# A change to a kernel

A Trainium2 kernel in Tile. Each change is traced through the code before it is run; then its result is given, and at the end why.

## The inputs

From the reference program:

~~~python
D_MODEL = 1024
BATCH = 1
SEQ = 512
DEPTH = 2
HEAD_DIM = 64
N_SLOTS = 8
DILATED_GROUPS = ((128, 1), (512, 4), (2048, 16))
N_GROUPS = len(DILATED_GROUPS)
HALF_SPAN = 64
BLK = 64
ATT_WIDTH = N_SLOTS * HEAD_DIM
QKV_WIDTH = N_GROUPS * 3 * ATT_WIDTH
ALIBI_MAX = 8.0
POOL_WINDOWS = (2, 4, 8, 16)
POOL_GROUP = 128
POOL_WIDTH = len(POOL_WINDOWS) * POOL_GROUP
IN_WIDTH = QKV_WIDTH + POOL_WIDTH + 2 * D_MODEL
D_FF = -(-8 * D_MODEL // (3 * 256)) * 256
ALPHA = (2 * DEPTH) ** 0.25
BETA = (8 * DEPTH) ** -0.25
LN_EPS = 1e-5
N_MOD = 6
kernel_name = "hybrid_dilated_attn_pool_deepnorm_adaln"
_drawn_inputs = setup_inputs
def setup_inputs(seed: int = 0) -> dict:
    key = jax.random.key(seed)
    ks = jax.random.split(key, 20)
    f32 = jnp.float32
    nrm = lambda k, shape, s: jax.random.normal(k, shape, f32) * s
    L = DEPTH
    return {
        "x": nrm(ks[0], (BATCH, SEQ, D_MODEL), 1.0),
        "c": nrm(ks[1], (BATCH, D_MODEL), 1.0),
        "w_ada": nrm(ks[2], (L, D_MODEL, N_MOD * D_MODEL), 0.2 * D_MODEL ** -0.5),
        "b_ada": nrm(ks[3], (L, N_MOD * D_MODEL), 0.01),
        "w_in": nrm(ks[4], (L, D_MODEL, IN_WIDTH), D_MODEL ** -0.5),
        "w_pool_mix": nrm(ks[5], (L, len(POOL_WINDOWS), POOL_GROUP, POOL_GROUP), POOL_GROUP ** -0.5),
        "pool_scale": 1.0 + nrm(ks[6], (L, POOL_WIDTH), 0.1),
        "w_att_out": nrm(ks[7], (L, ATT_WIDTH, D_MODEL), ATT_WIDTH ** -0.5),
        "w_pool_out": nrm(ks[8], (L, POOL_WIDTH, D_MODEL), POOL_WIDTH ** -0.5),
        "w_o": nrm(ks[9], (L, D_MODEL, D_MODEL), BETA * D_MODEL ** -0.5),
        "ln1_g": 1.0 + nrm(ks[10], (L, D_MODEL), 0.05),
        "ln1_b": nrm(ks[11], (L, D_MODEL), 0.02),
        "w_ffn_in": nrm(ks[12], (L, D_MODEL, 2 * D_FF), D_MODEL ** -0.5),
        "w_ffn_out": nrm(ks[13], (L, D_FF, D_MODEL), BETA * D_FF ** -0.5),
        "ln2_g": 1.0 + nrm(ks[14], (L, D_MODEL), 0.05),
        "ln2_b": nrm(ks[15], (L, D_MODEL), 0.02),
    }
def setup_inputs(seed=0):
    import zlib
    import numpy as np
    out = dict(_drawn_inputs(seed))
    spreads = {}
    factors = {'b_ada': 6.908}
    for name, (base, spread) in spreads.items():
        noise = np.random.default_rng([zlib.crc32(name.encode()), seed]).standard_normal(out[name].shape)
        drawn = base * np.exp(spread * noise) if base else spread * noise
        out[name] = __import__('jax').numpy.asarray(drawn.astype(out[name].dtype))
    for name, factor in factors.items():
        out[name] = (out[name] * factor).astype(out[name].dtype)
    return out
~~~

## The kernel

This version passes the check below.

~~~python
import math
from contextlib import ExitStack
import numpy as np
import concourse.bacc as bacc
import concourse.bass as bass
import concourse.tile as tile
from concourse import mybir
from concourse._compat import with_exitstack
from concourse.bass_utils import run_bass_kernel_spmd
F32 = mybir.dt.float32
F32R = mybir.dt.float32r
AF = mybir.ActivationFunctionType
ALU = mybir.AluOpType
D = 1024
S = 512
L = 2
HD = 64
NH = 8
NG = 3
RATES = (1, 4, 16)
SPAN = 64
ATT = NH * HD
WINDOWS = (2, 4, 8, 16)
DFF = 2816
P = 128
KD = D // P
KF = DFF // P
NT = S // P
ALPHA = (2 * L) ** 0.25
EPS = 1e-5
NEG = -1e30
NRES = 5
TAIL_MIX = "g0x8 g1 c0 g1x2 c0x4 g1x5 g2 c1 g2 c1x2 c0 c1 g2 c0 c1 g2x5 c0x2 c1 c2 c1 g3 c0 g3 c1 c2 g3 c2 hx2 g3 h c2 c1 c2 g3 c1 g3x2 h g3 c3x3 h nx2 c2 c3 h c2 c3 c2x2 nx5 c2 nx2 c3 n c3x3 nx2 c3"
TAIL_FFN = "g0 h g1 g0x3 h g0 c0 g2 c0 h c0 g1 h g1x3 g2 c0 c1 g2 c1 g3x2 c1 g2 c0 g2 c1 c0 hx2 c2 h g3 c0x2 g3x2 c0x2 h c2x2 nx2 c1x2 c2x2 nx2 c2 c1 c3 c1x2 c3x2 c1 c3 n c3 c2x3 n c2 nx3 c3 n c3x4 nx6"
TAIL_END = "g0x5 c0x2 g1x5 c0x2 c1x2 g2x5 c1x2 c2x2 e3 c2x2 c3x4"
NBR = 3
NW = 8
def slope(g, h):
    return 2.0 ** (-8.0 * (8 * g + h + 1) / 24.0)
class Net:
    def __init__(self, ctx, tc, a):
        self.tc = tc
        self.nc = tc.nc
        self.a = a
        pool = lambda name, bufs, **k: ctx.enter_context(tc.tile_pool(name=name, bufs=bufs, **k))
        self.cst = pool("cst", 1)
        self.sb = pool("sb", 1)
        self.ps = pool("ps", 1, space=bass.MemoryType.PSUM)
        self.dr = pool("dr", 1, space=bass.MemoryType.DRAM)
        self.n = 0
        self.plan = self.chunks()
        self.raws, self.ready = {}, {}
        self.pos = 0
        self.attn, self.ada, self.later = [], [], []
        self.gate = [[] for _ in range(2 * L)]
        self.scaled = set()
    def chunks(self):
        a, out = self.a, []
        res = lambda k: "w" if k < 4 else "g"
        for l in range(L):
            out += [(a["w_in"][l, k], res(k) if l == 0 else res(7 - k), -1) for k in range(KD)]
            out += [(a["w_in"][l, k], "w") for k in range(8, 12)]
            out += [(a["w_in"][l, k], "w") for k in range(36, 40)]
            out += [(a["w_in"][l, k], "w") for k in range(12, 36)]
            for m in range(8):
                if m % 2 == 0:
                    out.append((a["w_pool_out"][l, m // 2], "w"))
                out.append((a["w_in"][l, 48 + m], "w"))
            for m in range(8):
                if m % 2 == 0:
                    out.append((a["w_att_out"][l, m // 2], "w"))
                out.append((a["w_in"][l, 40 + m], "w"))
            out += [(a["w_o"][l, k], "w" if 3 <= k < 7 else "g", 2 * l) for k in range(KD)]
            out += [(a["w_ffn_in"][l, m], "w" if m < 4 or m >= 2 * NBR else "g", -1 if m < 2 * NBR else None) for m in range(2 * KF)]
            out += [(a["w_ffn_out"][l, k], res(k - KF + NRES) if k >= KF - NRES else "w", 2 * l + 1) for k in range(KF)]
        return out
    def prefetch(self, loads, splits, scales=None):
        n = len(self.plan)
        scales = max(splits, scales or splits)
        loads = max(loads, scales)
        info = lambda i: (self.plan[i] + (None,))[2]
        for i in range(min(n, self.pos + loads)):
            if i not in self.raws and i not in self.ready:
                self.raws[i] = self.chunk(self.plan[i][0])
        for i in range(min(n, self.pos + scales)):
            if i in self.raws and i not in self.scaled and info(i) is not None and info(i) >= 0:
                assert not self.ada
                self.scaled.add(i)
                self.nc.gpsimd.tensor_mul(self.raws[i], self.raws[i], self.gate[info(i)][0])
        for i in range(min(n, self.pos + splits)):
            if i not in self.ready:
                raw = self.raws.pop(i)
                if self.plan[i][1] == "w":
                    hi, lo = (self.t("w", [P, D], F32R, NW) for _ in range(2))
                else:
                    hi, lo = self.g([P, D], F32R), self.g([P, D], F32R)
                self.split(hi, lo, raw, info(i) == -1)
                self.ready[i] = (hi, lo)
    def weights(self, loads=7, splits=3):
        self.prefetch(max(loads, 1), max(splits, 1), loads - 1)
        w = self.ready[self.pos]
        self.ready[self.pos] = True
        self.pos += 1
        return w
    def defer(self, n, fn):
        self.later.append([n, fn])
    def slot(self):
        due, keep = [], []
        for e in self.later:
            e[0] -= 1
            (due if e[0] <= 0 else keep).append(e)
        self.later = keep
        for e in due:
            e[1]()
        self.attn = [g for g in self.attn if next(g, True) is None]
        while self.ada:
            if next(self.ada[0], True) is None:
                break
            self.ada.pop(0)
    def drain(self):
        while self.later or self.attn or self.ada:
            self.slot()
    def name(self, s):
        self.n += 1
        return f"{s}_{self.n}"
    def t(self, tag, shape, dt, bufs):
        return self.sb.tile(shape, dt, tag=tag, name=self.name(tag), bufs=bufs)
    def g(self, shape=(P, 2, S), dt=F32):
        return self.t("g", list(shape), dt, 23)
    def bank(self, tag="mm"):
        return self.ps.tile([P, S], F32, tag=tag, name=self.name(tag), bufs={"mm": 4, "s": 2, "pt": 2}[tag])
    def consts(self):
        nc, a = self.nc, self.a
        self.ident = self.cst.tile([P, P], F32, name="ident")
        self.eps = self.cst.tile([P, 1], F32, name="eps")
        self.silc = self.cst.tile([P, D], F32, name="silc")
        self.tab = self.cst.tile([P, 4, 256], F32, name="tab")
        self.qsc = self.cst.tile([P, 8], F32, name="qsc")
        self.edge = self.cst.tile([P, 4, 2, 8], F32, name="edge")
        self.bcol = self.cst.tile([P, L, 48], F32, name="bcol")
        self.pcol = self.cst.tile([P, L, 4], F32, name="pcol")
        self.mod = self.cst.tile([P, L, 48], F32, name="modc")
        one = self.cst.tile([P, P], F32, name="one")
        row = self.g([1, D])
        nc.vector.memset(self.eps, EPS)
        nc.vector.memset(one, 1.0)
        nc.scalar.dma_start(out=row, in_=a["c"])
        nc.gpsimd.dma_start(out=self.ident, in_=a["k_ident"])
        nc.gpsimd.dma_start(out=self.bcol, in_=a["b_col"])
        b1 = self.bcol[:, :, 0:32].rearrange("p l (k e) -> p l k e", e=2)[:, :, :, 1]
        for b in (b1, self.bcol[:, :, 32:48]):
            nc.gpsimd.tensor_scalar(b, b, 1.0, None, op0=ALU.add)
        nc.scalar.activation(row, row, AF.Silu)
        nc.scalar.activation(self.t("nm", [P, 1], F32, 4), self.eps, AF.Sqrt)
        self.one = one
        self.sbank = [self.bank() for _ in range(2)]
        for hf in range(2):
            nc.tensor.matmul(self.sbank[hf], lhsT=one[0:1], rhs=row[:, hf * S : hf * S + S], start=True, stop=True)
    def warm(self, n):
        for _ in range(n):
            self.nc.tensor.matmul(self.bank()[:, 0:P], lhsT=self.one, rhs=self.one, start=True, stop=True)
    def more_consts(self):
        nc, a = self.nc, self.a
        nc.gpsimd.dma_start(out=self.qsc, in_=a["k_qsc"])
        nc.gpsimd.dma_start(out=self.tab, in_=a["k_tab"])
        nc.gpsimd.dma_start(out=self.edge, in_=a["k_edge"])
        nc.gpsimd.dma_start(out=self.pcol, in_=a["p_col"])
    def chunk(self, src):
        raw = self.t("raw", [P, D], F32, 6)
        self.nc.sync.dma_start(out=raw, in_=src)
        return raw
    def split(self, dst_hi, dst_lo, src, pool=False):
        self.nc.scalar.copy(dst_hi, src)
        (self.nc.gpsimd if pool else self.nc.vector).tensor_sub(dst_lo, src, dst_hi.bitcast(F32))
    def ada_load(self, l, m):
        return self.chunk(self.a["w_ada"][l, m])
    def ada_part(self, l, m, raw):
        self.nc.vector.scalar_tensor_tensor(raw, raw, 1.0, self.silc, op0=ALU.mult, op1=ALU.mult, accum_out=self.mod[:, l, m : m + 1])
    def ada_bias(self, l, m, n):
        c = slice(m, m + n)
        self.nc.vector.tensor_add(self.mod[:, l, c], self.mod[:, l, c], self.bcol[:, l, c])
    def ada_run(self, lc, mc, lg, mg, out):
        nc = self.nc
        cols = [(lc, mc + i) for i in range(16)] if lc < L else []
        jobs = cols + [(lg, mg + i) for i in range(KD)]
        raws = {}
        for i in range(len(jobs) + 1):
            if i < len(jobs):
                raws[i] = self.ada_load(*jobs[i])
            if i >= 1:
                self.ada_part(*jobs[i - 1], raws.pop(i - 1))
            if i and i == len(cols):
                self.ada_bias(lc, mc, 16)
            yield
        self.ada_bias(lg, mg, KD)
        yield
        yield
        pt = self.bank("pt")
        nc.tensor.transpose(pt[0:KD, 0:P], self.mod[:, lg, mg : mg + KD], self.ident)
        gr = self.t("gr", [KD, P], F32, 1)
        nc.vector.tensor_copy(gr, pt[0:KD, 0:P])
        d = self.dr.tile([1, D], F32, tag="dg", name=self.name("dg"), bufs=2)
        nc.gpsimd.dma_start(out=d.rearrange("o (k p) -> (o k) p", k=KD), in_=gr)
        row = self.g([P, D])
        nc.gpsimd.dma_start(out=row, in_=d.broadcast_to([P, D]))
        out.append(row)
    def mm3(self, out, whi, wlo, xhi, xlo, first, last):
        mm = self.nc.tensor.matmul
        mm(out, lhsT=whi, rhs=xhi, start=first, stop=False)
        mm(out, lhsT=whi, rhs=xlo, start=False, stop=False)
        mm(out, lhsT=wlo, rhs=xhi, start=False, stop=last)
    def proj(self, out, w, x, ks, woff=0, cols=slice(None), ends=None):
        hi, lo = w
        a, b = ends or (ks[0], ks[-1])
        for k in ks:
            o = woff + k * P
            xk = x(k)
            self.mm3(out[:, cols], hi[:, o : o + P], lo[:, o : o + P], xk[:, 0, cols], xk[:, 1, cols], k == a, k == b)
    def rstd(self, ss, n=1, scale=1.0 / D):
        nc = self.nc
        r = self.t("rs", [P, n], F32, 4)
        ve = self.t("ve", [P, n], F32, 4)
        tmp = self.t("nt", [P, n], F32, 4)
        nc.scalar.activation(r, ss, AF.Sqrt, bias=self.eps, scale=scale)
        nc.vector.tensor_scalar(ve, ss, -0.5 * scale, -0.5 * EPS, op0=ALU.mult, op1=ALU.add)
        nc.vector.reciprocal(r, r)
        if n == 1:
            nc.vector.scalar_tensor_tensor(tmp, r, ve, r, op0=ALU.mult, op1=ALU.mult)
        else:
            nc.vector.tensor_mul(tmp, r, ve)
            nc.vector.tensor_mul(tmp, tmp, r)
        nc.vector.scalar_tensor_tensor(r, tmp, 1.5, r, op0=ALU.add, op1=ALU.mult)
        return r
    def new_h(self):
        self.hA = [self.t("h", [P, 4, 2, S], F32R, 2) for _ in range(2)]
    def h(self, k):
        return self.hA[k // 4][:, k % 4]
    def h_turn(self, hn):
        nc = self.nc
        pbs = []
        for b in range(2):
            pb = self.bank("s")
            for i in range(4):
                k = 4 * b + i
                nc.tensor.transpose(pb[:, i * P : i * P + P], hn[:, k * P : k * P + P], self.ident)
            pbs.append(pb)
        return pbs
    def first_h(self):
        nc = self.nc
        xin = self.a["x"].rearrange("(r i) d -> r i d", r=NT)
        xs = [self.g([P, D]) for _ in range(NT)]
        for t in range(NT):
            nc.sync.dma_start(out=xs[t], in_=xin[t])
        hnT = [self.g([P, 2, S]) for _ in range(4)]
        hs = [self.g([P, D]) for _ in range(NT)]
        self.araw = {}
        self.first_ada(0, 0)
        self.prefetch(1, 0)
        self.first_ada(1, 0)
        mv = self.t("mv4", [P, NT, 2], F32, 1)
        nm = self.t("nm4", [P, NT], F32, 1)
        rs = {}
        def stat(t):
            st = self.t("bst", [P, 2, 6], F32, 2)
            for i in range(2):
                nc.vector.bn_stats(out=st[:, i, :], in_=xs[t][:, i * S : i * S + S])
            nc.vector.bn_aggr(out=mv[:, t], in_=st)
        def stat_act(t):
            ns = self.t("nm", [P, 1], F32, 4)
            nc.scalar.activation(hs[t], xs[t], AF.Identity, scale=1.0 / D, accum_out=mv[:, t, 0:1])
            nc.scalar.activation(ns, mv[:, t, 0:1], AF.Copy, scale=-(D ** -0.5))
            nc.scalar.activation(hs[t], xs[t], AF.Square, bias=ns, scale=D ** -0.5, accum_out=mv[:, t, 1:2])
        def root(t):
            nc.vector.tensor_scalar(nm[:, t : t + 2], mv[:, t : t + 2, 0], -1.0, None, op0=ALU.mult)
            rs[t // 2] = self.rstd(mv[:, t : t + 2, 1], 2, 1.0)
        def norm(t, eng):
            r = rs[t // 2][:, t % 2 : t % 2 + 1]
            eng.tensor_scalar(hs[t], xs[t], nm[:, t : t + 1], r, op0=ALU.add, op1=ALU.mult)
        late = []
        def turn(t, rest=()):
            for b in range(2):
                pb = self.bank("pt" if b else "s")
                for i in range(4):
                    k = 4 * b + i
                    nc.tensor.transpose(pb[:, i * P : i * P + P], hs[t][:, k * P : k * P + P], self.ident)
                for i in range(2):
                    o = hnT[2 * b + i][:, :, t * P : t * P + P]
                    s = pb[:, i * 2 * P : (i + 1) * 2 * P].rearrange("p (a n) -> p a n", a=2)
                    if (b, i) in rest:
                        late.append((o, s))
                    else:
                        nc.scalar.copy(o, s)
        def silc(hf):
            nc.scalar.copy(self.silc[:, hf * S : hf * S + S], self.sbank[hf])
        stat(0)
        stat(1)
        root(0)
        norm(0, nc.gpsimd)
        norm(1, nc.gpsimd)
        stat_act(2)
        silc(0)
        stat(3)
        root(2)
        silc(1)
        norm(2, nc.vector)
        norm(3, nc.gpsimd)
        turn(0)
        turn(1)
        self.ada_part(0, 0, self.araw[0][0])
        self.ada_part(0, 1, self.araw[0][1])
        self.ada_bias(0, 0, 2)
        turn(2)
        turn(3, ((0, 1), (1, 0), (1, 1)))
        self.warm(9)
        self.prefetch(1, 1)
        return hnT, late
    def first_ada(self, k, stage):
        if stage == 0:
            self.araw[k] = [self.ada_load(0, 2 * k + c) for c in range(2)]
        else:
            for c in range(2):
                self.ada_part(0, 2 * k + c, self.araw[k][c])
            self.ada_bias(0, 2 * k, 2)
    def first_h_tile(self, hnT, k, late=()):
        nc = self.nc
        hh = self.h(k)
        src = hnT[k // 2][:, k % 2, :]
        nc.vector.tensor_scalar(src, src, self.mod[:, 0, 2 * k + 1 : 2 * k + 2], self.mod[:, 0, 2 * k : 2 * k + 1], op0=ALU.mult, op1=ALU.add)
        nc.scalar.copy(hh[:, 0, :], src)
        for o, i in late:
            nc.vector.tensor_copy(o, i)
        nc.vector.tensor_sub(hh[:, 1, :], src, hh[:, 0, :].bitcast(F32))
    def values(self, l, hnT, late=()):
        nc = self.nc
        self.vb = [self.g([P, 2, S]) for _ in range(NT)]
        w, pv = {}, {}
        def part(k, p, g, steps=(0, 1, 2)):
            hh, tk, c = self.h(k), slice(p * P, p * P + P), slice(g * S, g * S + S)
            for i in steps:
                hi, wi = ((0, 0), (1, 0), (0, 1))[i]
                nc.tensor.matmul(pv[p, g], lhsT=hh[:, hi, tk], rhs=w[k][wi][:, c], start=k == 0 and i == 0, stop=k == KD - 1 and i == 2)
        def done(p, g):
            if (p + g) % 2:
                nc.vector.tensor_copy(self.vb[p][:, g, :], pv[p, g])
            else:
                nc.scalar.copy(self.vb[p][:, g, :], pv[p, g])
        if hnT is not None:
            first = [(p, g) for g in range(2) for p in range(NT)][:7]
            for (p, g), tag in zip(first, ["mm"] * 4 + ["s"] * 2 + ["pt"]):
                pv[p, g] = self.bank(tag)
            self.first_h_tile(hnT, 0, late)
            self.first_ada(1, 1)
            for k in range(KD):
                w[k] = self.weights(2, 2 if k + 1 < KD else 1)
                if k + 2 < KD:
                    self.first_ada(k + 2, 0)
                for i in range(3):
                    for p, g in first:
                        part(k, p, g, (i,))
                    if i == 0 and k + 1 < KD:
                        self.first_h_tile(hnT, k + 1)
                if k + 2 < KD:
                    self.first_ada(k + 2, 1)
            for p, g in first:
                done(p, g)
            rest = [(3, 1)]
        else:
            rest = [(p, g) for p in range(NT) for g in range(2)]
        for p, g in rest:
            pv[p, g] = self.bank("pt" if p in (0, 3) else "mm")
            for k in range(KD):
                if k not in w:
                    w[k] = self.weights(4, 1)
                part(k, p, g)
                if hnT is None and k % 4 == 3:
                    yield
            if (p, g) == (3, 1):
                self.prefetch(4, 2)
            done(p, g)
        self.vs = [self.g([P, 2, S]) for _ in range(3)]
        def shifted(j, vp):
            for b, tag in enumerate(("s", "pt")):
                sh = range(4) if b == 0 else range(4, 5)
                pt = self.bank(tag)
                for i, s in enumerate(sh):
                    nc.tensor.transpose(pt[:, i * P : i * P + P], vp[:, s].rearrange("d u c -> d (u c)"), self.ident)
                for i, s in enumerate(sh):
                    o = self.vs[s // 2][:, s % 2, j * P : j * P + P]
                    if i % 2:
                        nc.scalar.copy(o, pt[:, i * P : i * P + P])
                    else:
                        nc.vector.tensor_copy(o, pt[:, i * P : i * P + P])
        for j in range(4):
            self.slot()
            pb = self.bank()
            self.proj(pb, self.weights(), self.h, range(KD))
            self.defer(2, lambda j=j, vp=self.padded(pb): shifted(j, vp))
    def padded(self, pb):
        nc = self.nc
        vp = self.t("kp", [P, 5, 8, 16], F32, 4)
        src = pb.rearrange("d (c u t) -> d t u c", c=16, u=8)
        nc.gpsimd.memset(vp[:, 0, 0:4], 0.0)
        nc.gpsimd.memset(vp[:, 4, 4:8], 0.0)
        nc.scalar.copy(vp[:, 0:4, 4:8], src[:, :, 0:4])
        nc.vector.tensor_copy(vp[:, 1:5, 0:4], src[:, :, 4:8])
        return vp
    def stacked(self, full, his, los):
        nc = self.nc
        sides = (slice(0, 64), slice(64, 128))
        for h, hs in enumerate(sides):
            nc.scalar.copy(his[h][hs], full[hs])
        for h, hs in enumerate(sides):
            nc.vector.tensor_sub(los[h], full[hs], his[h][hs].bitcast(F32))
    def key_tiles(self, pb):
        full = self.padded(pb)
        ks = [self.t("kp", [P, 5, 8, 16], F32R, 4) for _ in range(3)]
        self.stacked(full, ks, (ks[2][0:64], ks[2][64:128]))
        self.nc.gpsimd.tensor_copy(ks[0][64:128], ks[0][0:64].bitcast(F32))
        self.nc.gpsimd.tensor_copy(ks[1][0:64], ks[1][64:128].bitcast(F32))
        return ks
    def query_tiles(self, pb, j):
        full = self.t("q0", [P, S], F32, 2)
        o = full.rearrange("d (t c) -> d t c", t=4)
        self.nc.scalar.activation(o, pb.rearrange("d (c t) -> d t c", t=4), AF.Copy, scale=self.qsc[:, j : j + 1])
        q = self.g([P, 2, S], F32R)
        self.stacked(full, (q[:, 0], q[:, 1]), (q[64:128, 0], q[0:64, 1]))
        return q
    def pair_queries(self, pb, sc):
        q = self.g([P, 2, S], F32R)
        self.nc.scalar.activation(q[:, 0], pb, AF.Copy, scale=sc)
        self.nc.vector.scalar_tensor_tensor(q[:, 1], pb, sc, q[:, 0].bitcast(F32), op0=ALU.mult, op1=ALU.subtract)
        return q
    def pair_keys(self, pb):
        nc = self.nc
        ks = [self.g([P, NT, 2, P], F32R) for _ in range(2)]
        src = pb.rearrange("d (t k) -> d t k", t=NT)
        sides = (slice(0, 64), slice(64, 128))
        for k in ks:
            for h, hs in enumerate(sides):
                nc.gpsimd.memset(k[hs, :, 1 - h].bitcast(F32), 0.0)
        for h, hs in enumerate(sides):
            nc.scalar.copy(ks[0][hs, :, h], src[hs])
        for h, hs in enumerate(sides):
            nc.vector.tensor_sub(ks[1][hs, :, h], src[hs], ks[0][hs, :, h].bitcast(F32))
        return ks
    def qk(self, l, j):
        out = {}
        for nm in ("q0", "k0", "q1", "k1", "q2", "k2"):
            self.slot()
            pb = self.bank()
            self.proj(pb, self.weights(), self.h, range(KD))
            if nm == "k0":
                out[nm] = self.key_tiles(pb)
            elif nm == "q0":
                out[nm] = self.query_tiles(pb, j)
            elif nm[0] == "q":
                out[nm] = self.pair_queries(pb, self.qsc[:, 4 + j : 5 + j])
            else:
                out[nm] = self.pair_keys(pb)
        return out
    def attention(self, j, x, res):
        nc = self.nc
        st = self.t("st", [P, 2, 4, 2, 2], F32, 2)
        sta = self.t("sta", [P, 4, 2, 2], F32, 2)
        pr, ptr, pvs = {}, {}, {}
        def scores(blk):
            s, tt = divmod(blk, 2)
            pr[blk] = self.g([P, 2, 2, 256])
            sc = [self.bank("s") for _ in range(2)]
            for ti in range(2):
                t = 2 * tt + ti
                tk = slice(t * P, t * P + P)
                mm = nc.tensor.matmul
                for h in range(2):
                    if s == 0:
                        hs = slice(64 * h, 64 * h + 64)
                        o = sc[h][:, ti * 256 : ti * 256 + 256]
                        q, ks = x["q0"][:, h, tk], x["k0"]
                        k = lambda z: z[:, t : t + 2].rearrange("d b u c -> d (b u c)")
                        mm(o, lhsT=q, rhs=k(ks[h]), start=True, stop=False)
                        mm(o, lhsT=q[hs], rhs=k(ks[2])[hs], start=False, stop=True)
                    else:
                        o = sc[ti][:, h * 256 : h * 256 + 256]
                        q, ks = x[f"q{h + 1}"], x[f"k{h + 1}"]
                        k = lambda z: z[:, t].rearrange("d h k -> d (h k)")
                        self.mm3(o, q[:, 0, tk], q[:, 1, tk], k(ks[0]), k(ks[1]), True, True)
            for ti in range(2):
                t = 2 * tt + ti
                for h in range(2):
                    o = pr[blk][:, h, ti]
                    if s == 0:
                        tb, acc = (0 if t == 0 else 2 if t == 3 else 1), sta[:, t, h]
                        i0, i1, o2 = sc[h][:, ti * 256 : ti * 256 + 256], self.tab[:, tb], o
                    else:
                        acc = st[:, 1, t, h]
                        i0 = sc[ti].rearrange("q (g h k) -> q h g k", g=2, h=2)[:, h]
                        i1, o2 = (z.rearrange("q (g k) -> q g k", g=2) for z in (self.tab[:, 3], o))
                    nc.vector.tensor_tensor_reduce(
                        out=o2, in0=i0, in1=i1, op0=ALU.add, op1=ALU.min,
                        scale=-slope(s, 2 * j + h), scalar=3e38, accum_out=acc[:, 0:1],
                    )
                    nc.scalar.activation(o, o, AF.Exp, bias=acc[:, 0:1], scale=-1.0, accum_out=acc[:, 1:2])
        def transposes(blk):
            ptr[blk] = self.g([P, 2, S])
            if blk < 2:
                for h in range(2):
                    pt = self.bank("pt")
                    for ti in range(2):
                        for b in range(2):
                            c = (2 * ti + b) * P
                            nc.tensor.transpose(pt[:, c : c + P], pr[blk][:, h, ti, b * P : b * P + P], self.ident)
                    if h:
                        nc.vector.tensor_copy(ptr[blk][:, h], pt)
                    else:
                        nc.scalar.copy(ptr[blk][:, h], pt)
            else:
                pt = self.bank("pt")
                for h in range(2):
                    for ti in range(2):
                        c = (2 * h + ti) * P
                        nc.tensor.transpose(pt[:, c : c + P], pr[blk][:, h, ti, 0:P], self.ident)
                o = ptr[blk].rearrange("k h (t b q) -> k (h t) b q", t=2, b=2)
                i = pr[blk].rearrange("q h t (b k) -> q (h t) b k", b=2)
                nc.vector.transpose(o[:, :, 1], i[:, :, 1])
                nc.scalar.copy(o[:, :, 0], pt.rearrange("k (a q) -> k a q", a=4))
        def values(blk):
            s, tt = divmod(blk, 2)
            if tt == 0:
                pvs[s] = self.bank()
            pv = pvs[s]
            for ti in range(2):
                t = 2 * tt + ti
                for b in range(2):
                    for h in range(2):
                        hd = (2 * j + h) * HD
                        c = (2 * ti + b) * P
                        rhs = ptr[blk][:, h, c : c + P]
                        if s == 0:
                            o = pv[64 * h : 64 * h + 64].rearrange("d (c t) -> d t c", t=4)[:, t]
                            v = self.vs[(t + b) // 2][:, (t + b) % 2, hd : hd + HD]
                        else:
                            o = pv[64 * h : 64 * h + 64, t * P : t * P + P]
                            v = self.vb[t][:, b, hd : hd + HD]
                        nc.tensor.matmul(o, lhsT=v, rhs=rhs, start=b == 0, stop=b == 1)
        def exchange():
            d1 = self.dr.tile([P, 16], F32, tag="d1", name=self.name("d1"), bufs=2)
            nc.gpsimd.dma_start(out=d1, in_=sta.rearrange("q t h e -> q (t h e)"))
            nc.gpsimd.dma_start(out=st[:, 0].rearrange("q p h e -> q p (h e)"), in_=d1.rearrange("(p c) (t e) -> (c t) p e", p=4, t=4))
        wt = self.t("wt", [P, 2, 2, 4], F32, 2)
        def weigh():
            nmn = self.t("nmn", [P, 4, 2], F32, 2)
            es = self.t("es", [P, 2, 2, 4], F32, 2)
            z = self.t("z1", [P, 2, 4], F32, 2)
            nc.vector.tensor_tensor(nmn, st[:, 0, :, :, 0], st[:, 1, :, :, 0], op=ALU.min)
            for s in range(2):
                nc.vector.tensor_sub(wt[:, s], nmn.rearrange("q p h -> q h p"), st[:, s, :, :, 0].rearrange("q p h -> q h p"))
            nc.scalar.activation(wt, wt, AF.Exp)
            for s in range(2):
                nc.vector.tensor_mul(es[:, s], wt[:, s], st[:, s, :, :, 1].rearrange("q p h -> q h p"))
            nc.vector.tensor_add(z, es[:, 0], es[:, 1])
            nc.vector.reciprocal(z, z)
            for s in range(2):
                nc.vector.tensor_mul(wt[:, s], wt[:, s], z)
        def spread():
            pt = self.bank("pt")
            nc.tensor.transpose(pt[0:16, 0:P], wt.rearrange("q s h p -> q (s h p)"), self.ident)
            wr = self.t("wr", [16, P], F32, 2)
            nc.vector.tensor_copy(wr, pt[0:16, 0:P])
            d2 = self.dr.tile([2, 2, S], F32, tag="d2", name=self.name("d2"), bufs=2)
            nc.gpsimd.dma_start(out=d2.rearrange("s h (p i) -> (s h p) i", p=4), in_=wr)
            wb = self.g([P, 2, S])
            for h in range(2):
                nc.gpsimd.dma_start(out=wb[64 * h : 64 * h + 64], in_=d2[:, h][None].broadcast_to([64, 2, S]))
            return wb
        def combine(wb):
            for s in range(2):
                nc.vector.tensor_mul(wb[:, s], pvs[s], wb[:, s])
            nc.vector.tensor_add(wb[:, 0], wb[:, 0], wb[:, 1])
            at = self.g([P, 2, S], F32R)
            self.split(at[:, 0], at[:, 1], wb[:, 0])
            res.append(at)
        for i in range(4):
            scores(i)
            if i >= 1:
                transposes(i - 1)
            if i == 2:
                exchange()
            if i >= 2:
                values(i - 2)
            yield
        transposes(3)
        values(2)
        weigh()
        yield
        values(3)
        wb = spread()
        yield
        yield
        combine(wb)
    def pooling(self, l, res):
        nc = self.nc
        mix = self.t("q0", [P, 4, P], F32, 2)
        nc.gpsimd.dma_start(out=mix, in_=self.a["w_mix"][l])
        mw = self.g([P, 2, 4, P], F32R)
        self.split(mw[:, 0], mw[:, 1], mix)
        def mixed(g, pp):
            pm = self.bank()
            self.mm3(pm, mw[:, 0, g], mw[:, 1, g], pp[:, 0], pp[:, 1], True, True)
            po = self.g([P, 2, S], F32R)
            sc = self.pcol[:, l, g : g + 1]
            nc.scalar.activation(po[:, 0], pm, AF.Copy, scale=sc)
            nc.vector.scalar_tensor_tensor(po[:, 1], pm, sc, po[:, 0].bitcast(F32), op0=ALU.mult, op1=ALU.subtract)
            res.append(po)
        for g, win in enumerate(WINDOWS):
            self.slot()
            pb = self.bank()
            self.proj(pb, self.weights(), self.h, range(KD))
            E = S + 16
            u = self.g([P, D])
            nc.gpsimd.memset(u[:, 0:8], 0.0)
            nc.gpsimd.memset(u[:, 8 + S : E], 0.0)
            nat = lambda z, p: z.rearrange("c (t u s p) -> c p s t u", t=4, u=8, s=4)[:, p]
            cls = lambda z, p: z.rearrange("c (p s u t) -> c p s t u", p=4, s=4, u=8)[:, p]
            for p in range(4):
                nc.scalar.copy(nat(u[:, 8 : 8 + S], p), cls(pb, p))
            cur = self.g([P, D])
            nc.vector.tensor_add(cur[:, 1:E], u[:, 0 : E - 1], u[:, 1:E])
            lo, hi, sft = 1, E, 1
            for i in range(g):
                nb = self.g([P, D])
                lo, hi = lo + sft, hi - sft
                nc.vector.tensor_add(nb[:, lo:hi], cur[:, lo - sft : hi - sft], cur[:, lo + sft : hi + sft])
                cur = nb
                sft *= 2
            for i in range(2):
                o = cur[:, 8:16] if i == 0 else cur[:, S : S + 8]
                nc.vector.tensor_mul(o, o, self.edge[:, g, i])
            v = u[:, 8 : 8 + S]
            nc.vector.scalar_tensor_tensor(v, cur[:, 8 : 8 + S], 1.0 / win, v, op0=ALU.mult, op1=ALU.subtract)
            pp = self.g([P, 2, S], F32R)
            def parts(cur=cur, v=v, pp=pp, nat=nat, cls=cls):
                for p in range(4):
                    nc.scalar.copy(cls(cur[:, 0:S], p), nat(v, p))
                self.split(pp[:, 0], pp[:, 1], cur[:, 0:S])
            self.defer(1, parts)
            self.defer(3, lambda g=g, pp=pp: mixed(g, pp))
    def gates(self, l, pooled):
        nc = self.nc
        ty = []
        for m in range(8):
            self.slot()
            if m % 2 == 0:
                wp = self.weights()
                tm = self.g([P, 2, S])
                ty += [tm[:, 0], tm[:, 1]]
            pg = self.bank()
            self.proj(pg, self.weights(), self.h, range(KD))
            nc.scalar.activation(ty[m], pg, AF.Sigmoid)
            py = self.bank()
            self.proj(py, wp, lambda k: pooled[k], range(4), woff=(m % 2) * S)
            nc.vector.tensor_mul(ty[m], ty[m], py)
        return ty
    def merge(self, l, att, ty):
        nc = self.nc
        out = []
        for m in range(8):
            self.slot()
            if m % 2 == 0:
                wa = self.weights()
                sg = self.g([P, 2, S])
            pg = self.bank()
            self.proj(pg, self.weights(), self.h, range(KD))
            s = sg[:, m % 2]
            nc.scalar.activation(s, pg, AF.Sigmoid)
            if m == 7:
                self.prefetch(7, 6)
            py = self.bank()
            self.proj(py, wa, lambda k: att[k], range(4), woff=(m % 2) * S)
            nc.vector.tensor_mul(s, s, py)
            nc.vector.tensor_add(s, s, ty[m])
            mg = self.g([P, 2, S], F32R)
            self.split(mg[:, 0], mg[:, 1], s)
            out.append(mg)
        self.drain()
        return out
    def tail(self, src, nres, rows, xsrc, xdst, nxt, script, calls):
        nc = self.nc
        K = len(src)
        tags = ("s", "s", "pt", "pt", "mm", "mm", "mm", "mm")
        acc = [[self.bank(tags[2 * t + hf]) for hf in range(2)] for t in range(NT)]
        def gemm(t, k, w, hfs=(0, 1)):
            hi, lo = w
            tk = slice(t * P, t * P + P)
            mm = nc.tensor.matmul
            for part, ws in ((0, (hi, lo)), (1, (hi,))):
                for wi, wx in enumerate(ws):
                    for hf in hfs:
                        mm(acc[t][hf], lhsT=src[k][:, part, tk], rhs=wx[:, hf * S : hf * S + S],
                               start=k == 0 and part == 0 and wi == 0, stop=k == K - 1 and part == 1)
        for k in range(K - nres):
            w = self.weights()
            for t in range(NT):
                gemm(t, k, w)
        g, b = rows()
        res = {k: self.weights(4, 1) for k in range(K - nres, K)}
        nc.scalar.activation(self.t("nm", [P, 1], F32, 4), self.eps, AF.Sqrt)
        chains, at = {}, [K - nres] * NT
        for tok in script.split():
            tok, n = (tok.split("x") + ["1"])[:2]
            for i in range(int(n)):
                if tok[0] in calls:
                    calls[tok[0]]()
                elif tok[0] == "c":
                    next(chains[int(tok[1])], None)
                else:
                    t = int(tok[1])
                    if t not in chains:
                        x = self.g([P, D])
                        nc.gpsimd.dma_start(out=x, in_=xsrc(t))
                        chains[t] = self.chain(t, acc[t], x, g, b, xdst(t), nxt)
                    if tok[0] == "e":
                        for hf in range(2):
                            for k in range(K - nres, K):
                                gemm(t, k, res[k], (hf,))
                    else:
                        gemm(t, at[t], res[at[t]])
                        at[t] += 1
    def chain(self, t, acc, x, g, b, dst, nxt):
        nc = self.nc
        z, hn = self.g([P, D]), self.g([P, D])
        sm = self.t("sm", [P, 2], F32, 4)
        half = [slice(hf * S, hf * S + S) for hf in range(2)]
        for hf, c in enumerate(half):
            nc.vector.scalar_tensor_tensor(z[:, c], x[:, c], ALPHA, acc[hf], op0=ALU.mult, op1=ALU.add, accum_out=sm[:, hf : hf + 1])
        nm = self.t("nm", [P, 1], F32, 4)
        ss = self.t("ss", [P, 1], F32, 4)
        nc.vector.tensor_scalar(nm, sm[:, 0:1], sm[:, 1:2], -1.0 / D, op0=ALU.add, op1=ALU.mult)
        nc.scalar.activation(hn, z, AF.Square, bias=nm, scale=1.0, accum_out=ss)
        yield
        nc.vector.scalar_tensor_tensor(x, z, nm, g, op0=ALU.add, op1=ALU.mult)
        yield
        r = self.rstd(ss)
        yield
        if nxt is None:
            for c in half:
                nc.vector.scalar_tensor_tensor(z[:, c], x[:, c], r, b[:, c], op0=ALU.mult, op1=ALU.add)
                nc.sync.dma_start(out=dst[:, c], in_=z[:, c])
            return
        sm2 = self.t("sm", [P, 2], F32, 4)
        nc.vector.scalar_tensor_tensor(z, x, r, b, op0=ALU.mult, op1=ALU.add, accum_out=sm2[:, 0:1])
        nc.gpsimd.dma_start(out=dst, in_=z)
        nm = self.t("nm", [P, 1], F32, 4)
        ss = self.t("ss", [P, 1], F32, 4)
        nc.vector.tensor_scalar(nm, sm2[:, 0:1], -1.0 / D, None, op0=ALU.mult)
        nc.scalar.activation(hn, z, AF.Square, bias=nm, scale=1.0, accum_out=ss)
        yield
        r = self.rstd(ss)
        nc.vector.tensor_mul(nm, nm, r)
        nc.scalar.activation(hn, z, AF.Identity, bias=nm, scale=r)
        yield
        pbs = self.h_turn(hn)
        yield
        tmp = [self.t("q0", [P, 4, P], F32, 2) for _ in range(2)]
        l, which = nxt
        for q in range(2):
            for i in range(4):
                m = 16 * which + 8 * q + 2 * i
                sh, sc = self.mod[:, l, m : m + 1], self.mod[:, l, m + 1 : m + 2]
                nc.vector.tensor_scalar(tmp[q][:, i, :], pbs[q][:, i * P : i * P + P], sc, sh, op0=ALU.mult, op1=ALU.add)
            nc.scalar.copy(self.hA[q][:, :, 0, t * P : t * P + P], tmp[q])
            yield
        for q in range(2):
            hh = self.hA[q][:, :, :, t * P : t * P + P]
            nc.vector.tensor_sub(hh[:, :, 1], tmp[q], hh[:, :, 0].bitcast(F32))
            yield
    def rows(self, l, i):
        nc = self.nc
        g = self.g([P, D])
        b = self.g([P, D])
        nc.gpsimd.dma_start(out=g, in_=self.a[f"ln{i}_g"][l : l + 1, :].broadcast_to([P, D]))
        nc.gpsimd.dma_start(out=b, in_=self.a[f"ln{i}_b"][l : l + 1, :].broadcast_to([P, D]))
        return g, b
    def ffn_in(self, l, br):
        nc = self.nc
        gt = [None] * KF
        def fin(m, pa, pb):
            tmp = self.g([P, 2, S])
            nc.scalar.activation(tmp[:, 0], pa, AF.Silu)
            nc.vector.tensor_mul(tmp[:, 1], tmp[:, 0], pb)
            gt[m] = self.g([P, 2, S], F32R)
            self.split(gt[m][:, 0], gt[m][:, 1], tmp[:, 1])
        for i in range(2 * NBR):
            self.proj(br[i][1], br[i][0], self.h, range(KD), cols=slice(256, 512))
            if i % 2:
                self.prefetch(4, (i + 1) // 2)
                fin(i // 2, br[i - 1][1], br[i][1])
        for m in range(NBR, KF):
            pq = []
            for i in range(2):
                self.slot()
                pb = self.bank()
                self.proj(pb, self.weights(), self.h, range(KD))
                pq.append(pb)
            fin(m, *pq)
        return gt
    def run(self):
        a = self.a
        self.consts()
        xs = [self.dr.tile([NT, P, D], F32, name=f"xs{i}") for i in range(3)]
        xin = a["x"].rearrange("(r i) d -> r i d", r=NT)
        xout = a["out"].rearrange("(r i) d -> r i d", r=NT)
        xsrc = [lambda t: xin[t]] + [lambda t, s=s: s[t] for s in xs]
        xdst = [lambda t, s=s: s[t] for s in xs] + [lambda t: xout[t]]
        hnT, late = self.first_h()
        self.new_h()
        for l in range(L):
            if l == 0:
                for _ in self.values(0, hnT, late):
                    pass
                self.more_consts()
            else:
                for _ in vals:
                    pass
            pooled, att = [], []
            self.pooling(l, pooled)
            self.ada.append(self.ada_run(l, 16, l, 32, self.gate[2 * l]))
            for j in range(4):
                x = self.qk(l, j)
                self.attn.append(self.attention(j, x, att))
            ty = self.gates(l, pooled)
            merged = self.merge(l, att, ty)
            self.new_h()
            br = []
            def bridge():
                for i in range(2 * NBR):
                    pb = self.bank("mm" if i >= 2 else "pt")
                    for ks in (range(4), range(4, 8)):
                        self.proj(pb, br[i][0], self.h, ks, cols=slice(0, 256), ends=(0, 7))
                        if ks[-1] == 7:
                            br[i] = (br[i][0], pb)
                        yield
            pre = bridge()
            calls = {"h": lambda: br.append((self.weights(4, 1), None)), "n": lambda: next(pre)}
            self.tail(merged, KD, lambda: self.rows(l, 1), xsrc[2 * l], xdst[2 * l], (l, 1), TAIL_MIX, calls)
            self.ada.append(self.ada_run(l + 1, 0, l, 40, self.gate[2 * l + 1]))
            gt = self.ffn_in(l, br)
            self.drain()
            if l + 1 < L:
                self.new_h()
            ahead = iter(range(1, 20))
            more = l + 1 < L
            vals = self.values(l + 1, None) if more else None
            calls = {"h": lambda: self.prefetch(4, min(8, next(ahead))), "n": lambda: next(vals)}
            self.tail(gt, NRES, lambda: self.rows(l, 2), xsrc[2 * l + 1], xdst[2 * l + 1],
                      (l + 1, 0) if more else None, TAIL_FFN if more else TAIL_END, calls)
@with_exitstack
def encoder(ctx: ExitStack, tc: tile.TileContext, a):
    with tc.manual_schedule():
        Net(ctx, tc, a).run()
def constants():
    ident = np.eye(P, dtype=np.float32)
    tab = np.zeros((4, P, 256), np.float32)
    row, col = np.arange(P)[:, None], np.arange(256)[None, :]
    for v, t in enumerate((0, 1, 3)):
        qt = 128 * t + 16 * (row % 8) + 4 * (row // 8 % 4) + row // 32
        kt = 128 * t - 64 + 16 * (col // 16) + 4 * (col % 4) + col // 4 % 4
        d = np.abs(kt - qt)
        ok = (d <= SPAN) & (kt >= 0) & (kt < S)
        tab[v] = np.where(ok, -d, NEG)
    step = lambda z: 32 * (z % 4) + 4 * (z // 4 % 8) + z // 32 % 4
    d = np.abs(step(col) - step(row))
    r21 = slope(2, 0) / slope(1, 0)
    tab[3] = np.where(col < 128, np.where(d <= SPAN, -4.0 * d, NEG), np.where(d % 4 == 0, -4.0 * r21 * d, NEG))
    qsc = np.zeros((P, 8), np.float32)
    for s in range(2):
        for j in range(4):
            for h in range(2):
                qsc[64 * h : 64 * h + 64, 4 * s + j] = HD**-0.5 / slope(s, 2 * j + h)
    edge = np.ones((4, 2, 8), np.float32)
    t = np.arange(S)
    for g, w in enumerate(WINDOWS):
        cnt = np.clip(t + w // 2, 0, S) - np.clip(t - w // 2, 0, S)
        edge[g, 0], edge[g, 1] = w / cnt[:8], w / cnt[-8:]
    c = np.ascontiguousarray
    return {
        "k_ident": ident,
        "k_tab": c(tab.transpose(1, 0, 2)),
        "k_qsc": qsc,
        "k_edge": c(np.broadcast_to(edge, (P, 4, 2, 8))),
    }
def layout(i):
    c = np.ascontiguousarray
    i = {k: np.asarray(v) for k, v in i.items()}
    w_in = i["w_in"]
    tile_m = lambda w: w.reshape(L, KD, P, -1, P).transpose(0, 3, 2, 1, 4).reshape(L, -1, P, D)
    qkv = w_in[:, :, : 9 * ATT].reshape(L, D, NG, 3, 4, P)
    v12 = qkv[:, :, 1:, 2].reshape(L, KD, P, 2 * ATT)
    v0 = tile_m(c(qkv[:, :, 0, 2]).reshape(L, D, ATT))
    qk = tile_m(c(qkv[:, :, :, :2].transpose(0, 1, 4, 2, 3, 5)).reshape(L, D, 24 * P))
    rest = tile_m(w_in[:, :, 9 * ATT :])
    out_w = lambda w: w.reshape(L, 4, P, 4, 2, P).transpose(0, 3, 2, 4, 1, 5).reshape(L, 4, P, D)
    f = i["w_ffn_in"].reshape(L, D, 2, KF, P).transpose(0, 1, 3, 2, 4).reshape(L, D, 2 * DFF)
    ada = i["w_ada"].reshape(L, D, 6, KD, P).transpose(0, 2, 3, 4, 1)
    cols = ada[:, [0, 1, 3, 4]].reshape(L, 2, 2, KD, P, D).transpose(0, 1, 3, 2, 4, 5)
    ada = np.concatenate([cols.reshape(L, 32, P, D), ada[:, [2, 5]].reshape(L, 16, P, D)], axis=1)
    b_ada = i["b_ada"].reshape(L, 6, KD, P)
    b_col = b_ada[:, [0, 1, 3, 4]].reshape(L, 2, 2, KD, P).transpose(0, 1, 3, 2, 4).reshape(L, 32, P)
    b_col = np.concatenate([b_col, b_ada[:, [2, 5]].reshape(L, 16, P)], axis=1).transpose(2, 0, 1)
    return {
        "x": c(i["x"].reshape(4, 8, 4, 4, D).transpose(3, 2, 1, 0, 4).reshape(S, D)),
        "c": c(i["c"].reshape(1, D)),
        "w_ada": c(ada),
        "b_col": c(b_col),
        "w_in": c(np.concatenate([v12, v0, qk, rest], axis=1)),
        "w_mix": c(i["w_pool_mix"].transpose(0, 2, 1, 3)),
        "p_col": c(i["pool_scale"].reshape(L, 4, P).transpose(2, 0, 1)),
        "w_att_out": c(out_w(i["w_att_out"])),
        "w_pool_out": c(out_w(i["w_pool_out"])),
        "w_o": c(i["w_o"].reshape(L, KD, P, D)),
        "ln1_g": c(i["ln1_g"]),
        "ln1_b": c(i["ln1_b"]),
        "w_ffn_in": c(tile_m(f)),
        "w_ffn_out": c(i["w_ffn_out"].reshape(L, KF, P, D)),
        "ln2_g": c(i["ln2_g"]),
        "ln2_b": c(i["ln2_b"]),
        **constants(),
    }
def kernel(**inputs):
    arrays = layout(inputs)
    nc = bacc.Bacc("TRN2", target_bir_lowering=False, num_devices=1)
    a = {}
    for n, v in arrays.items():
        a[n] = nc.dram_tensor(n, v.shape, mybir.dt.from_np(v.dtype), kind="ExternalInput").ap()
    a["out"] = nc.dram_tensor("out", (S, D), F32, kind="ExternalOutput").ap()
    with tile.TileContext(nc) as tc:
        encoder(tc, a)
    r = run_bass_kernel_spmd(nc, [arrays], core_ids=[0])
    return np.ascontiguousarray(r.results[0]["out"].reshape(4, 4, 8, 4, D).transpose(3, 2, 1, 0, 4)).reshape(1, S, D)
~~~

## The check

Each version is built for the chip and then run in the instruction-level simulator with its race detector on. The run must end, and the outputs must be finite and agree with the reference within bounds. A version can fail by a data race, a semaphore race, a deadlock, NaN or inf, wrong values, a read of memory that it has not written, or a refusal by the build. The simulator fills memory that was never written with NaN and refuses most reads of bytes that still belong to an earlier tile. Tile gives a tile its slot at its first write; tiles of one tag take their slots in the order in which the code first writes them, while other ready work may be reordered; a deadlock over slots is found when the kernel is built.

## Change 1, to the kernel above

~~~diff
--- before.py
+++ after.py
@@ -397,7 +397,7 @@
             self.defer(2, lambda j=j, vp=self.padded(pb): shifted(j, vp))
     def padded(self, pb):
         nc = self.nc
-        vp = self.t("kp", [P, 5, 8, 16], F32, 4)
+        vp = self.t("kp", [P, 5, 8, 16], F32, 5)
         src = pb.rearrange("d (c u t) -> d t u c", c=16, u=8)
         nc.gpsimd.memset(vp[:, 0, 0:4], 0.0)
         nc.gpsimd.memset(vp[:, 4, 4:8], 0.0)
@@ -413,10 +413,12 @@
             nc.vector.tensor_sub(los[h], full[hs], his[h][hs].bitcast(F32))
     def key_tiles(self, pb):
         full = self.padded(pb)
-        ks = [self.t("kp", [P, 5, 8, 16], F32R, 4) for _ in range(3)]
-        self.stacked(full, ks, (ks[2][0:64], ks[2][64:128]))
-        self.nc.gpsimd.tensor_copy(ks[0][64:128], ks[0][0:64].bitcast(F32))
-        self.nc.gpsimd.tensor_copy(ks[1][0:64], ks[1][64:128].bitcast(F32))
+        ks = [self.t("kp", [P, 5, 8, 16], F32R, 5) for _ in range(4)]
+        self.stacked(full, ks, (ks[2][0:64], ks[3][64:128]))
+        for k in (ks[0], ks[2]):
+            self.nc.gpsimd.tensor_copy(k[64:128], k[0:64].bitcast(F32))
+        for k in (ks[1], ks[3]):
+            self.nc.gpsimd.tensor_copy(k[0:64], k[64:128].bitcast(F32))
         return ks
     def query_tiles(self, pb, j):
         full = self.t("q0", [P, S], F32, 2)
@@ -473,12 +475,11 @@
                 mm = nc.tensor.matmul
                 for h in range(2):
                     if s == 0:
-                        hs = slice(64 * h, 64 * h + 64)
                         o = sc[h][:, ti * 256 : ti * 256 + 256]
                         q, ks = x["q0"][:, h, tk], x["k0"]
                         k = lambda z: z[:, t : t + 2].rearrange("d b u c -> d (b u c)")
                         mm(o, lhsT=q, rhs=k(ks[h]), start=True, stop=False)
-                        mm(o, lhsT=q[hs], rhs=k(ks[2])[hs], start=False, stop=True)
+                        mm(o, lhsT=q, rhs=k(ks[2 + h]), start=False, stop=True)
                     else:
                         o = sc[ti][:, h * 256 : h * 256 + 256]
                         q, ks = x[f"q{h + 1}"], x[f"k{h + 1}"]
@@ -580,18 +581,19 @@
             self.split(at[:, 0], at[:, 1], wb[:, 0])
             res.append(at)
         for i in range(4):
-            scores(i)
             if i >= 1:
                 transposes(i - 1)
+            scores(i)
             if i == 2:
                 exchange()
-            if i >= 2:
-                values(i - 2)
+            if i == 3:
+                values(0)
+                values(1)
             yield
         transposes(3)
+        weigh()
+        yield
         values(2)
-        weigh()
-        yield
         values(3)
         wb = spread()
         yield
@@ -927,7 +929,7 @@
     }
 def kernel(**inputs):
     arrays = layout(inputs)
-    nc = bacc.Bacc("TRN2", target_bir_lowering=False, num_devices=1)
+    nc = bacc.Bacc("TRN2", target_bir_lowering=False, num_devices=1, dynamic_dma_scratch_size=8192)
     a = {}
     for n, v in arrays.items():
         a[n] = nc.dram_tensor(n, v.shape, mybir.dt.from_np(v.dtype), kind="ExternalInput").ap()
~~~

### Trace

1. Hunks in order.
 (a) `padded`: tag "kp" goes from 4 to 5 buffers.
 (b) `key_tiles`: four F32R tiles instead of three. The low parts go to `ks[2][0:64]` and `ks[3][64:128]`, with four GpSimd half copies.
 (c) `scores`, s == 0: the second matmul takes all 128 partitions of `q` and `ks[2 + h]`.
 (d) `attention`: `transposes(i - 1)` moves before `scores(i)`; `values(0)` moves to i == 3, ahead of `values(1)`; `weigh()` precedes `values(2)`. Tags "g" (23), "pt" (2), "s" (2), "mm" (4).
 (e) `bacc.Bacc` gets `dynamic_dma_scratch_size=8192`.

2. Space. A kp tile is 5*8*16*4 = 2560 bytes per partition, and one is added. The Trainium skill's SBUF page counts a 16 KiB DMA-descriptor reserve; the new argument names 8 KiB, so room should grow rather than shrink. The growth is small; no sum is needed.

3. Are the bytes of the four key tiles all written? `stacked` writes `his[0][0:64]` and `his[1][64:128]`, that is ks[0] and ks[1]. The subtractions write ks[2][0:64] and ks[3][64:128]. The loops `k[64:128], k[0:64].bitcast(F32)` for ks[0], ks[2] and `k[0:64], k[64:128].bitcast(F32)` for ks[1], ks[3] fill the other halves. `padded` fills b = 0..4 entirely: two memsets and two copies. Every byte has a writer.

4. Is the product right? `q[:, 0]` holds head 0's high part on 0:64 and its low part on 64:128. Against ks[0] it gives hi*hi + lo*hi; against ks[2] it gives hi*lo + lo*lo. For head 1, `q[:, 1]` has hi on 64:128 and lo on 0:64, and ks[1], ks[3] match. The extra lo*lo term brings the sum nearer to the full product. One start and one stop remain per output, in order on TensorE, so values stay correct.

5. Do five kp slots suffice? qk(j+1) k0 writes full plus four. The old full is free after `stacked`; the old ks[0..3] are last read by scores(1), which runs in the slot call just before k0 (attention step 2). In `values`, four padded tiles with a delay of two fit as well. The kp order closes.

6. Data order in `attention`. `exchange` at i == 2 follows scores(0) and scores(1), which write `sta`. `weigh` follows scores(3) and the exchange. `values(2)` and `values(3)` follow transposes(2) and transposes(3); `combine` comes last. `pvs[0]` and `pvs[1]` are taken later than before, so mm pressure falls. No dataflow fault.

7. What does the new order do to the 23 "g" slots? Attention j takes steps 1 to 8 in consecutive slot calls, with combine at step 8. During qk(3), attention 2 is at step 3 in the third call. Live: vb 4, vs 3, pooled 4, two `at`, x(2) without q0: q1, k1 (2), q2, k2 (2) = 6, q0(3) 1: 20. After step 2: ptr0, pr1: 22. Step 3: ptr1 makes 23, pr1 goes, pr2 makes 23. Then q1(3) is a 24th.
 Does that stop? TensorE's next work is q1's projection, then transposes(2), whose pr2 is already complete, then scores(3), whose "s" banks were already read by the Vector reductions. The scores(3) matmuls end the six x(2) tiles, and q1(3) gets a slot. This one resolves itself.

8. The same count for attention 3, which runs in `gates`. Call 1: attention 2 step 7, attention 3 scores(0): 11 + two at + wb + x(3) 7 + pr0 = 22; `tm` of m = 0 makes 23. Call 2: `combine` wants a third `at`; transposes(0) on TensorE frees pr0, so it gets one, and wb then goes. ptr0 is taken; scores(1) ends q0(3); pr1 is taken. Live: vb 4, vs 3, pooled 4, at 3, x(3) 6, tm 1, ptr0, pr1 = 23. For m = 1 nothing new is taken.

9. Call 3, new order. `transposes(1)`: both halves go to the two "pt" banks, pr1 ends, ptr1 takes its slot: still 23, with ptr0 and ptr1 both held. `scores(2)` then needs pr2, a 24th tile. Its first write is the Vector `tensor_tensor_reduce`, which waits for a slot.
 Which release could come?
 - ptr0 and ptr1 end with values(0) and values(1), now placed after scores(3) in call 4.
 - The six x(3) tiles end with the scores(3) matmuls. These need the two "s" banks, still held by scores(2), whose reading reductions wait for pr2. They also stand behind transposes(2) on TensorE, which reads pr2.
 - vs, vb, at, pooled and tm are all read later still.
 So pr2 waits on work that stands behind its own readers.

10. Did the old order avoid this? There, call 3 was scores(2), transposes(1), values(0). While pr2 waited, transposes(1) needed only pr1 and freed it. ptr1 then waited for values(0), which needed only ptr0 and stood next on TensorE. The following `tm` waited for scores(3), which stood ahead of transposes(2). The 23 slots sufficed only because those releases came ahead of anything needing the blocked tile; the new order removes each.

11. Could reordering rescue it? values(0) itself has its inputs ready, and its mm bank comes after the pg and py of m = 2. If the builder were free to hoist it over transposes(2) and scores(3) on TensorE, ptr0 would be freed. The code runs under `tc.manual_schedule()`, whose body is not printed; its name suggests code order per engine. That leaves some doubt.

12. Weighing. Key arithmetic, kp slots, space and dataflow hold. The "g" tag is one tile short at attention 3's `scores(2)` in `gates`, with TensorE held at `transposes(2)` ahead of every release. The forecast is a slot deadlock found at the build, unless values(0) is hoisted.

Verdict before the run: it deadlocks (chance of passing: 24 in 100).

### Result

The version deadlocked.

~~~text
DeadlockException: Deadlock detected!
Tile raw_518_2938 (needed by I-2939, InstDMACopy from kernel.py::170) is waiting for a slot of tag 'raw' of pool 'sb' (bufs=6); all of that tag's slots are held by raw_459_2588, raw_470_2651, raw_475_2659, raw_487_2744, raw_498_2828, raw_503_2836.
Tile g_494_2802 (needed by I-2817, InstCustomDveAnt from kernel.py::499) is waiting for a slot of tag 'g' of pool 'sb' (bufs=23); all of that tag's slots are held by g_108_588, g_109_589, g_110_590, g_168_950, g_180_1013, g_189_1066, g_201_1124, g_319_1797, g_398_2246, g_427_2405, g_439_2490, g_440_2491, g_451_2555, g_462_2618, g_463_2619, g_473_2657, g_479_2707, g_480_2710, g_491_2789, g_55_246, g_56_247, g_57_248, g_58_249.
If the tiles on a line above must be live at the same time, raise bufs= for their tag or give some of them another tag.
  line 937, in kernel: with tile.TileContext(nc) as tc:
~~~

## Trying a fix

Step 9 found it: g_494_2802 is attention 3's pr2, first written by I-2817. The 23 holders include ptr0 (g_480_2710) and ptr1 (g_491_2789), both kept by `if i == 3:`. The raw_518_2938 line follows from that stall. `values(0)` must follow `scores(2)` within its own step.

~~~diff
--- before.py
+++ after.py
@@ -587,7 +587,6 @@
             if i == 2:
                 exchange()
-            if i == 3:
-                values(0)
-                values(1)
+            if i >= 2:
+                values(i - 2)
             yield
         transposes(3)
~~~

TensorE can finish the scores(2) matmuls and values(0) without pr2, so ptr0 ends and pr2 gets its slot. The tm of m = 2 is then a 24th tile, but transposes(2) has a complete pr2 and the scores(3) matmuls end six x(3) tiles. The mm bank is taken as early as in the passing kernel. Later steps have spare g slots. The halved DMA scratch and layer 1, not yet reached, remain small risks. Chance of passing: 86 in 100.

The patched version passed the check.

The run confirms that the patched order fits 23 "g" slots in both layers and bears out the forecast; it was not run on a chip. The patch cures the fault for the check. It gives up one part of the change: `values(0)` is again in step i == 2, apart from `values(1)`. "`values(0)` must follow `scores(2)`" is too strict: with 23 "g" slots and the rest of the changed order kept, it has to stand ahead of the blocked `transposes(2)`, and a place before `scores(2)` meets that too.

## Why change 1 failed

A tile takes its slot at its first write, as stated under the check, and gives it up after its last reader, which is Tile's release of a tile once all its accesses are done. With a full tag, some holder's last reader must therefore be able to run without the waiting tile.

Before the change, `scores(2)` stood ahead of `transposes(1)`, so pr2 was first written before ptr1 and got the slot that `transposes(1)` freed by ending pr1. ptr1 then got the slot of ptr0, which `values(0)` ended in the same call. Neither release needed pr2. In the changed order ptr1 comes first and takes the slot of pr1, and `values(0)` stands behind `transposes(2)` and `scores(3)`, which cannot finish without pr2.

On a chip. The build stops while the instructions are being ordered, so no program exists and nothing reaches a chip.

The trace in hindsight. The forecast was right. Steps 8 and 9 decided it: the 23 live tiles and the 24th, pr2, agree with the printed holders one for one.

Step 10 says "the new order removes each". That is too much: `transposes(1)` still stands ahead of `transposes(2)` and still releases pr1, whose slot goes to ptr1, as step 9 itself says. What moved is `transposes(1)` relative to `scores(2)`, so that ptr1 now comes before pr2, then `values(0)`, and `scores(3)` relative to `transposes(2)`. The patched version passed with `transposes(2)` still ahead of `scores(3)`, so that swap alone does not deadlock.

Step 11 rested on the unprinted body of `tc.manual_schedule()`. The result settles that doubt for this build: `values(0)` was not hoisted in time to free ptr0.

To carry over. When a change moves the first write of a tile of a shared, fully used tag, or the reader that frees one, recount the live tiles at the fullest call. Check that some holder's last reader can run without the waiting tile: neither the work ahead of it on its engine (where `tc.manual_schedule()` keeps code order) nor a bank or other slot that it needs may depend on that tile.
